# A change to a kernel

A Trainium2 kernel in raw Bass. Each change is traced through the code before it is run; then its result is given, and at the end why.

## The inputs

From the reference program:

~~~python
D_MODEL = 1024
BATCH = 1
SEQ = 256
DEPTH = 2
N_MIXERS = 4
D_FF = 2816
MEM_LEN = 256
X_HEADS = 4
X_HEAD_DIM = 128
X_WIDTH = X_HEADS * X_HEAD_DIM
POOL_WINDOWS = (2, 4, 8, 16)
POOL_GROUPS = len(POOL_WINDOWS)
POOL_GROUP_DIM = D_MODEL // POOL_GROUPS
DIFF_HEAD_DIM = 64
DIFF_HEADS = D_MODEL // (2 * DIFF_HEAD_DIM)
DIFF_QK = DIFF_HEADS * 2 * DIFF_HEAD_DIM
DIFF_V = DIFF_HEADS * 2 * DIFF_HEAD_DIM
Q_BLOCK = 128
MLSTM_HEADS = 4
MLSTM_HEAD_DIM = D_MODEL // MLSTM_HEADS
MLSTM_CONV = 4
MLSTM_CHUNK = 64
GLA_HEADS = 4
GLA_KEY_DIM = D_MODEL // 2 // GLA_HEADS
GLA_VALUE_DIM = D_MODEL // GLA_HEADS
GLA_GATE_RANK = 16
GLA_TAU = 16.0
GLA_CHUNK = 64
NORM_EPS = 1e-6
SUBLN_EPS = 1e-5
POOL_IN = D_MODEL + X_WIDTH
DIFF_IN = 2 * DIFF_QK + DIFF_V + X_WIDTH
MLSTM_IN = 4 * D_MODEL + 2 * MLSTM_HEADS + X_WIDTH
GLA_IN = 2 * GLA_HEADS * GLA_KEY_DIM + 2 * D_MODEL + GLA_GATE_RANK + X_WIDTH
MIX_OUT = D_MODEL + X_WIDTH
DEPTH_2 = 1
N_MEM = 256
NEG_INF = -1e30
def setup_inputs(seed=0):
    out = dict(first_inputs(seed))
    for name, value in second_inputs(seed + 1).items():
        if name != "x":
            out[name + "_2"] = value
    return out
def setup_inputs(seed=0):
    import zlib
    import numpy as np
    out = dict(_drawn_inputs(seed))
    spreads = {}
    factors = {'mem_norm_g': 5.274, 'diff_norm_g': 3.784}
    for name, (base, spread) in spreads.items():
        noise = np.random.default_rng([zlib.crc32(name.encode()), seed]).standard_normal(out[name].shape)
        drawn = base * np.exp(spread * noise) if base else spread * noise
        out[name] = __import__('jax').numpy.asarray(drawn.astype(out[name].dtype))
    for name, factor in factors.items():
        out[name] = (out[name] * factor).astype(out[name].dtype)
    return out
~~~

## The kernel

This version passes the check below. Parts that the changes do not touch are left out, as marked.

~~~python
import math
from contextlib import ExitStack
import numpy as np
import concourse.bass as bass
from concourse import mybir
F32 = mybir.dt.float32
F32R = mybir.dt.float32r
ALU = mybir.AluOpType
ACT = mybir.ActivationFunctionType
AX = mybir.AxisListType
P = 128
D = 1024
S = 256
KT = D // P
# ... lines 15 to 19 left out
RING = 3
# ... lines 21 to 31 left out
GAIN = {name: KT * n for n, name in enumerate(GAINS)}
DIFF_G = KT * len(GAINS)
N_VECS = DIFF_G + 1
TABLES = {}
# ... lines 36 to 42 left out
def tables():
    t = np.zeros((P, N_TABLES), np.float32)
    def put(name, a):
        at, width = TABLES[name]
# ... lines 47 to 83 left out
class Plan:
# ... lines 85 to 94 left out
        self.stat = 0
# ... lines 96 to 99 left out
        self.y_copied = 0
# ... lines 101 to 106 left out
        self.mem = 0
        self.hn = 0
    def add(self, kind, **k):
        k["kind"] = kind
        self.items.append(k)
        return k
# ... lines 113 to 126 left out
    def statistic(self, of, slot):
        self.add("stat", n=self.stat, of=of, slot=slot)
        self.stat += 1
# ... lines 130 to 138 left out
        it = self.add("prep", gain=gain, resid=resid, first=self.acts, acts_free=self.acts_users,
                      x_new=self.x_new, y=self.y, y_chunk=self.y_chunk, x_turned=self.x_turned, n=self.stat,
                      double=double, wait=wait)
# ... lines 142 to 210 left out
    def project(self, source, col, dest, at, of="x"):
# ... lines 212 to 215 left out
    def project_tokens(self, source, col, dest, at, of="x"):
        for k_half in range(2):
            self.chunk("rows_half", (*source, "half", (k_half, col)), e=self.e, k_half=k_half, dest=dest, at=at,
                       of=of, acts=self.acts if of == "x" else self.mem, free=self.bank_free(2))
# ... lines 220 to 306 left out
        self.pl, self.units, self.which = pl, units, which
        self.squared = self.normed = self.split = 0
# ... lines 309 to 324 left out
def make_plan():
    pl = Plan()
# ... lines 327 to 331 left out
        pl.draining = True
        for step in steps:
            assert step() != "blocked"
        pl.draining = False
# ... lines 336 to 363 left out
    pl.draining = True
    while next(ticks, "end") != "end":
        pass
    pl.draining = False
# ... lines 368 to 376 left out
        pl.tile_at[t] = pl.mixed
# ... lines 378 to 414 left out
    pl.ffn("ffn_w_up", "ffn_w_down", (1, 1), [
        lambda: pl.add("load_mem2_tok", c=pl.c),
        lambda: mem_stat(1),
        lambda: pl.spread("mem")])
    pl.prep("both", 0.5, pl.last_down, double=True)
    w = ("w_in_2", 0)
    moba = [unit_of(h, shape=CAUSAL, table="mask", scale=64 ** -0.5, q=("q", h // 2), k=("k", h // 2),
                    rows=(64 * (h % 2), 64 * (h % 2) + 64), v=("v", 64 * h), v_width=64, out="mix",
                    tile=h // 2, out_row=64 * (h % 2)) for h in range(8)]
    ret = [unit_of(h, shape=CAUSAL, table="decay", scale=1.0, q=("k", 4 + h // 2), k=("k", 6 + h // 2),
                   rows=(64 * (h % 2), 64 * (h % 2) + 64), v=("v", 512 + h * P), out="obuf") for h in range(4)]
    ticks = pl.ticks(moba[0:4] + ret + moba[4:8])
    norms = HeadNorms(pl, ret, "ret")
    pl.project(w, 0, "q", 0)
    pl.spread("x")
    pl.project(w, 512, "k", 0)
    pl.rope("q", 0, "moba", pl.read - 1)
    pl.project(w, 1536, "k", 4)
    pl.rope("k", 0, "moba", pl.read - 1)
    pl.ready(moba[0:4])
    pl.project(w, 1792, "k", 6)
    pl.rope("k", 4, "ret", pl.read - 1)
# ... lines 437 to 447 left out
    pl.add("gate_silu", read=pl.read - 1, at=0)
# ... lines 449 to 451 left out
    pl.add("gate_silu", read=pl.read - 1, at=2)
# ... lines 453 to 499 left out
def lay_out_chunk(inputs, source, out):
    name, idx, how, at = source
# ... lines 502 to 509 left out
        out.reshape(P, 4, 512)[...] = v.transpose(1, 0, 2)
    elif how == "cols":
        v = w.reshape(KT, P, -1)[:, :, at:at + COLS].transpose(1, 0, 2)
        out.reshape(P, KT, COLS)[...] = v
    elif how == "rows":
        v = w[2 * P * at:2 * P * (at + 1)].reshape(2, P, D).transpose(1, 0, 2)
        out.reshape(P, 2, D)[...] = v
    else:
        out.reshape(P, 8, COLS)[...] = w.reshape(8, P, COLS).transpose(1, 0, 2)
def build(nc, A, plan):
    items = plan.items
    N = plan.c
    assert len(plan.chunks) == N
    with ExitStack() as ctx:
        def sb(name, shape, dt=F32):
            return ctx.enter_context(nc.sbuf_tensor(name, shape, dt))
        def sem(name):
            return ctx.enter_context(nc.semaphore(name))
        raw = sb("raw", [P, RAW, CHUNK])
        w_hi = sb("w_hi", [P, RING, CHUNK], F32R)
        w_lo = sb("w_lo", [P, RING, CHUNK], F32R)
        x = sb("x_res", [P, 2, D])
        acts_h = sb("acts_h", [P, KT, S], F32R)
        acts_l = sb("acts_l", [P, KT, S], F32R)
        mix_h = sb("mix_h", [P, 12, S], F32R)
        mix_l = sb("mix_l", [P, 12, S], F32R)
        mem_k = sb("mem_k", [P, KT, S])
        mem_v = sb("mem_v", [P, 2, D])
        work = sb("work", [P, 3 * KT * S])
        obuf = sb("obuf", [P, KT, S])
        sq = sb("sq", [P, KT, S])
        four = sb("four", [P, 4, 512])
# ... lines 542 to 548 stand in the diff
        both_g = sb("both_g", [P, KT])
        tabs = sb("tabs", [P, N_TABLES])
        q_t = work[:, 0:KT * S].rearrange("p (k t) -> p k t", t=S)
        k_t = work[:, KT * S:2 * KT * S].rearrange("p (k t) -> p k t", t=S)
# ... lines 553 to 556 left out
        mem_tok = v_t
# ... lines 558 to 562 left out
        dests = {"q": q_t, "k": k_t, "xq": xq, "rg": xq, "mem_k": mem_k[:]}
        tok_dests = {"v": v_t, "mem_v": mem_v[:]}
        mem_sources = {"mem": k_t, "mem2": obuf[:]}
        mem_base = {"mem": MEM_TILE, "mem2": 4}
# ... lines 567 to 569 left out
        rotated = sq[:, 4:6, :]
        unread = [sq[:, 2 * b:2 * b + 2, :].rearrange("p a b -> p (a b)") for b in range(4)]
        p_slots = [four[:, 0, :], four[:, 1, :], sq[:, 6:8, :].rearrange("p a b -> p (a b)")]
        pt_slots = [four[:, 2, :], four[:, 3, :]]
        gate_s = four[:, 0, :].rearrange("p (t f) -> p t f", t=2)
        mid_tok = [four[:, 1 + n, :].rearrange("p (t f) -> p t f", t=2) for n in range(2)]
# ... lines 576 to 581 stand in the diff
        lam_prod = masked[:, 1, 0:128].rearrange("p (a b) -> p a b", a=2)
        def table(name):
            at, width = TABLES[name]
            return tabs[:, at:at + width]
        def gain_col(name, kt):
            if name == "both":
                return both_g[:, kt:kt + 1]
            at = GAIN[name] + kt
            return vecs[:, at:at + 1]
        eps_col = {0: table("eps")[:, 0:1], 1: table("eps")[:, 1:2]}
        ident, ones = table("ident"), table("ones")
        acc_bank = [ctx.enter_context(nc.psum_tensor(f"acc{b}", [P, 512], F32)) for b in range(4)]
        prod_bank = [ctx.enter_context(nc.psum_tensor(f"prod{b}", [P, 512], F32)) for b in range(2)]
        aux = ctx.enter_context(nc.psum_tensor("aux", [P, 512], F32))
        o_bank = ctx.enter_context(nc.psum_tensor("o_bank", [P, 2, S], F32))
        acc = [b[:] for b in acc_bank]
        prod_flat = [b[:] for b in prod_bank]
        prod = [b[:].rearrange("p (a b) -> p a b", a=2) for b in prod_bank]
        score = acc[0:2]
        p_turned = acc[2:4]
# ... lines 602 to 606 left out
        lam_loaded = sem("lam_loaded")
        mem_loaded = sem("mem_loaded")
        mem_tok_loaded = sem("mem_tok_loaded")
        gain_row_loaded = sem("gain_row_loaded")
        hi_done = sem("hi_done")
        lo_done = sem("lo_done")
        chunk_used = sem("chunk_used")
# ... lines 614 to 625 left out
        mem_hi = sem("mem_hi")
        mem_lo = sem("mem_lo")
        y_squared = sem("y_squared")
# ... lines 629 to 636 stand in the diff
        score_done = sem("score_done")
        decayed = sem("decayed")
        max_done = sem("max_done")
# ... lines 640 to 657 left out
        by_name = {"acts_lo": acts_lo, "y_copied": y_copied, "exp_done": exp_done, "decayed": decayed,
# ... lines 659 to 678 left out
        def _(sp):
            weights = A["weights"]
            sp.dma_start(vecs[:], A["vecs"]).then_inc(vecs_loaded, 16)
            sp.dma_start(q_t[:, 0:4], A["x_t"][:, 0:4]).then_inc(xt_loaded[0], 16)
            sp.dma_start(raw[:, 0], weights[0]).then_inc(raw_loaded[0], 16)
            sp.dma_start(q_t[:, 4:8], A["x_t"][:, 4:8]).then_inc(xt_loaded[1], 16)
            sp.dma_start(raw[:, 1], weights[1]).then_inc(raw_loaded[1], 16)
            sp.dma_start(x[:], A["x"]).then_inc(x_loaded, 16)
            sp.dma_start(tabs[:], A["tabs"]).then_inc(tabs_loaded, 16)
# ... lines 688 to 698 left out
            for b in range(4):
                t, cols = piece(b)
                sp.wait_ge(x_new, first + b + 1)
                sp.dma_start(A["out"][:, t, cols], x[:, t, cols]).then_inc(stored, 16)
# ... lines 703 to 716 stand in the diff
                    pool.wait_ge(mixed, it["mixed"])
                    pool.dma_start(obuf[:], A["mem2_t"]).then_inc(mem_loaded, 16)
                elif kind == "second_squares":
                    pool.wait_ge(xf_done, 4)
                    pool.dma_start(grow[:], A["gain_rows"][1]).then_inc(gain_row_loaded, 16)
                elif kind == "post_sums" and it["row"] < 3:
                    pool.wait_ge(y_copied, it["y_copied"] + 4)
                    pool.dma_start(grow[:], A["gain_rows"][it["row"] + 1]).then_inc(gain_row_loaded, 16)
        @block.tensor
        def _(pe):
            seen = {"x": 0, "mem": 0, "mem2": 0}
            pending = []
            def column_passes(out, slot, a, moving_hi, moving_lo, first, last):
                wh, wl = w_hi[:, slot, a:a + P], w_lo[:, slot, a:a + P]
# ... lines 731 to 733 left out
            def token_passes(out, slot, a, still_hi, still_lo, first, last):
                wh, wl = w_hi[:, slot, a:a + 512], w_lo[:, slot, a:a + 512]
# ... lines 736 to 763 left out
            def columns_chunk(it):
                ready, hi, lo, base = operand(it["of"])
                slot, bank = it["c"] % RING, prod[it["e"] % 2]
# ... lines 767 to 776 left out
                mm.then_inc(chunk_used, 1)
            def tokens_chunk(it):
                of = it["of"]
                ready, hi, lo, base = operand(of)
                slot, k_half = it["c"] % RING, it["k_half"]
# ... lines 782 to 797 left out
                mm.then_inc(chunk_used, 1)
            def down_chunk(it):
                slot = it["c"] % RING
                for b in range(4):
# ... lines 802 to 807 left out
                    if b == 3:
                        mm.then_inc(chunk_used, 1)
# ... lines 810 to 819 left out
            def group_chunk(it):
                pe.wait_ge(acts_lo, it["acts"])
                for g in range(4):
# ... lines 823 to 831 left out
                    mm.then_inc(group_done if g < 3 else chunk_used, 1)
# ... lines 833 to 901 left out
            for it in items:
# ... lines 903 to 936 left out
                elif kind == "spread":
                    pe.wait_ge(rstd_done, it["stat"])
# ... lines 939 to 945 left out
                elif kind == "rope":
                    pe.wait_ge(prod_read, it["read"])
                    reader(pe, it["aux_reader"])
                    pe.matmul(aux[:], table("perm_" + it["which"]),
                              dests[it["dest"]][:, it["at"]:it["at"] + 2, :].rearrange("p a b -> p (a b)"),
# ... lines 951 to 957 left out
        def _(act):
            state = {"split": 0, "target": RING}
            def split(c):
                act.wait_ge(raw_loaded[c % RAW], 16 * (c // RAW + 1))
                if c >= RING:
                    act.wait_ge(chunk_used, c - RING + 1)
                act.copy(w_hi[:, c % RING], raw[:, c % RAW]).then_inc(hi_done, 1)
            def flush(upto=None):
                upto = state["target"] if upto is None else upto
                while state["split"] < min(upto, N):
                    split(state["split"])
                    state["split"] += 1
            def square(source, b):
                t, cols = piece(b)
                return act.activation(unread[b], source, ACT.Square, accum_out=ss[:, t, b // 2:b // 2 + 1])
            def acts_pair(it, bank):
                act.wait_ge(x_turned, it["x_turned"] + bank + 1)
                for i in range(2):
                    kt = 2 * bank + i
                    act.activation(acts_h[:, kt], acc[bank][:, i * S:(i + 1) * S], ACT.Copy,
                                   scale=gain_col(it["gain"], kt)).then_inc(acts_hi, 1)
            act.wait_ge(vecs_loaded, 16)
            for it in items:
                kind = it["kind"]
                if kind in ("up", "cols", "rows_half", "down", "group"):
                    flush()
                    if kind == "up" and it["k_half"]:
                        act.wait_ge(rstd_done, it["stat"])
                        for t in range(2):
                            if t:
                                act.wait_ge(chunk_used, it["c"] + 1)
# ... lines 989 to 993 left out
                            act.activation(gate_s[:, t], prod_flat[(it["e"] + t) % 2][:, 0:S], ACT.Silu,
                                           scale=rstd["x"][:, t:t + 1]).then_inc(silu_done, 1)
                    elif kind == "group":
                        for g in range(4):
                            if g < 3:
                                act.wait_ge(group_done, g + 1)
                            else:
                                act.wait_ge(chunk_used, it["c"] + 1)
                            for half in range(2):
                                act.activation(mix_h[:, 2 * g + half], prod[(it["e"] + g) % 2][:, half], ACT.Copy,
                                               scale=gain_col("pool_scale", 2 * g + half)).then_inc(mix_hi, 1)
                    state["target"] = it["c"] + 1 + RING
# ... lines 1006 to 1010 left out
                elif kind == "first_prep":
                    for kt in range(KT):
                        act.wait_ge(xt_loaded[kt // 4], 16)
                        act.activation(acts_h[:, kt], q_t[:, kt], ACT.Copy, scale=gain_col(it["gain"], kt)
                                       ).then_inc(acts_hi, 1)
                        if kt == 3:
                            flush(1)
                    flush(2)
                    act.wait_ge(x_loaded, 16)
                    for b in range(4):
                        t, cols = piece(b)
                        ins = square(x[:, t, cols], b)
                    ins.then_inc(squared, 1)
                    act.wait_ge(tabs_loaded, 16)
                elif kind == "prep":
                    flush(state["target"] - 1)
                    act.wait_ge(chunk_used, it["acts_free"])
                    act.wait_ge(acts_lo, it["first"])
                    for b in (0, 1):
                        act.wait_ge(x_new, it["x_new"] + b + 1)
                        t, cols = piece(b)
                        square(x[:, t, cols], b)
                    acts_pair(it, 0)
                    acts_pair(it, 1)
                    for b in (2, 3):
                        act.wait_ge(x_new, it["x_new"] + b + 1)
                        t, cols = piece(b)
                        ins = square(x[:, t, cols], b)
                    ins.then_inc(squared, 1)
                    acts_pair(it, 2)
                    acts_pair(it, 3)
                elif kind == "second_squares":
                    for b in range(4):
                        act.wait_ge(xf_done, b + 1)
                        t, cols = piece(b)
                        ins = square(x[:, t, cols], b)
                    ins.then_inc(squared, 1)
                elif kind == "post_sums":
                    flush(state["target"] - 1)
                    for b in range(4):
                        if b < 3:
                            act.wait_ge(acc_done, it["y"] + b - 2)
                        else:
                            act.wait_ge(chunk_used, it["y_chunk"])
                        square(acc[b], b).then_inc(y_squared, 1)
                elif kind == "mem_squares":
                    act.wait_ge(mem_tok_loaded, 16 * (it["which"] + 1))
                    for b in range(4):
                        t, cols = piece(b)
                        ins = square(mem_tok[:, t, cols], b)
                    ins.then_inc(squared, 1)
                elif kind == "mem_prep":
                    act.wait_ge(mem_loaded, 16 if it["source"] == "mem" else 32)
                    if it["users"]:
                        act.wait_ge(chunk_used, it["users"])
# ... lines 1066 to 1074 stand in the diff
                elif kind == "tick":
                    if it["T"] and it["T"][0]["table"] != "decay":
                        unit, j = it["T"]
# ... lines 1078 to 1084 left out
                    if it["S"] and it["S"][0]["table"] != "decay":
# ... lines 1086 to 1089 left out
                        for t, (at, width) in enumerate(unit["shape"]):
                            ins = act.activation(p_slots[j % 3][:, at:at + width], src[:, at:at + width], ACT.Exp,
                                                 bias=small[:, j % 3, 2 + t:3 + t], scale=unit["scale"],
                                                 accum_out=small[:, j % 3, 4 + t:5 + t])
                        ins.then_inc(exp_done, 1)
# ... lines 1095 to 1104 left out
                elif kind == "pool_split":
                    act.wait_ge(chunk_used, it["acts_free"])
# ... lines 1107 to 1110 left out
                elif kind == "head_squares":
# ... lines 1112 to 1114 left out
                    act.activation(hn_sq, obuf[:, 2 * pair:2 * pair + 2], ACT.Square).then_inc(hn_squared, 1)
                elif kind == "head_norm":
                    act.wait_ge(aux_done, it["aux"] + 1)
                    act.activation(hn_root.rearrange("p a b -> p (a b)"), aux[:], ACT.Sqrt,
                                   bias=eps_col[1 if it["which"] == "diff" else 0],
                                   scale=1.0 / P).then_inc(hn_rooted, 1)
# ... lines 1121 to 1125 left out
                elif kind == "gate_silu":
                    act.wait_ge(prod_read, it["read"])
                    act.activation(xq[:, it["at"]:it["at"] + 2], xq[:, it["at"]:it["at"] + 2],
                                   ACT.Silu).then_inc(gated, 1)
                elif kind == "lambda":
                    act.wait_ge(lam_part, 1)
# ... lines 1132 to 1138 stand in the diff
                                  ALU.subtract).then_inc(lo_done, 1)
            def flush(upto=None):
                upto = state["target"] if upto is None else upto
                while state["split"] < min(upto, N):
                    split(state["split"])
                    state["split"] += 1
            def own(ins):
# ... lines 1146 to 1156 stand in the diff
                    kt = 2 * bank + i
                    dve.scalar_tensor_tensor(out=acts_l[:, kt], in0=acc[bank][:, i * S:(i + 1) * S],
                                             scalar=gain_col(it["gain"], kt), in1=acts_h[:, kt].bitcast(F32),
                                             op0=ALU.mult, op1=ALU.subtract).then_inc(acts_lo, 1)
            def add_piece(it, b):
                t, cols = piece(b)
                if it["resid"] == "post":
                    dve.scalar_tensor_tensor(out=x[:, t, cols], in0=ybuf[:, t, cols], scalar=rstd["y"][:, t:t + 1],
                                             in1=x[:, t, cols], op0=ALU.mult, op1=ALU.add).then_inc(x_new, 1)
# ... lines 1166 to 1168 left out
                else:
                    dve.wait_ge(chunk_used, it["y_chunk"])
                dve.scalar_tensor_tensor(out=x[:, t, cols], in0=acc[b], scalar=it["resid"], in1=x[:, t, cols],
                                         op0=ALU.mult, op1=ALU.add).then_inc(x_new, 1)
            def weights(it):
# ... lines 1174 to 1176 left out
                if unit["table"] == "decay":
# ... lines 1178 to 1181 left out
                    dve.tensor_tensor(p[:, S:S + P], score[j % 2][:, S:S + P], d[:, 0:P],
                                      ALU.mult).then_inc(decayed, 1)
                else:
                    dve.wait_ge(exp_done, unit["max_n"][comp])
                    own(dve.reciprocal(small[:, j % 3, 6:8], small[:, j % 3, 4:6]))
                    if comp == 0:
                        for t, (at, width) in enumerate(unit["shape"]):
                            ins = dve.tensor_scalar(p[:, at:at + width], p[:, at:at + width],
                                                    small[:, j % 3, 6 + t:7 + t], None, ALU.mult)
                        if last:
                            ins.then_inc(weights_done, 1)
                        else:
                            own(ins)
                    else:
                        own(dve.tensor_scalar(small[:, j % 3, 6:8], small[:, j % 3, 6:8], lam[:, 8:9], None,
                                              ALU.mult))
                        for t, (at, width) in enumerate(unit["shape"]):
                            ins = dve.scalar_tensor_tensor(
# ... lines 1200 to 1202 left out
                        ins.then_inc(weights_done, 1)
            def tick(it):
                if it["S"] and it["S"][0]["table"] != "decay":
# ... lines 1206 to 1213 left out
                    for t, (at, width) in enumerate(unit["shape"]):
                        ins = dve.tensor_reduce(small[:, j % 3, t:t + 1], src[:, at:at + width], AX.X, ALU.max,
                                                negate=True)
                    own(ins)
                    dve.tensor_scalar(small[:, j % 3, 2:4], small[:, j % 3, 0:2], unit["scale"], None,
                                      ALU.mult).then_inc(max_done, 1)
                if it["V"] and it["V"][0]["out"] == "mix":
# ... lines 1221 to 1223 left out
                    for n in range(unit["out_tiles"]):
                        ins = dve.tensor_tensor(mix_l[r0:r1, unit["tile"] + n], o_bank[r0:r1, n],
                                                mix_h[r0:r1, unit["tile"] + n].bitcast(F32), ALU.subtract)
                        ins.then_inc(mixed, 1)
            dve.wait_ge(vecs_loaded, 16)
            own(dve.tensor_tensor(both_g[:], vecs[:, GAIN["final_norm_g"]:GAIN["final_norm_g"] + KT],
                                  vecs[:, GAIN["g_pre_mix"]:GAIN["g_pre_mix"] + KT], ALU.mult))
            for it in items:
                kind = it["kind"]
                if kind in ("up", "cols", "rows_half", "down", "group"):
                    flush()
# ... lines 1235 to 1240 stand in the diff
                                dve.wait_ge(aux_done, it["turned"])
                            dve.scalar_tensor_tensor(
                                out=mid_tok[m % 2][:, t], in0=prod_flat[(it["e"] + t) % 2][:, S:2 * S],
# ... lines 1244 to 1249 stand in the diff
                            else:
                                dve.wait_ge(half_done, it["half"])
                            dve.tensor_scalar(tok_dests[it["dest"]][:, t, it["at"]:it["at"] + 512],
                                              prod_flat[(it["e"] + t) % 2],
                                              rstd["x" if it["of"] == "x" else "mem"][:, t:t + 1], None,
                                              ALU.mult).then_inc(prod_read, 1)
                    elif kind == "cols":
                        dve.wait_ge(rb_done, it["rb"])
                        dve.wait_ge(chunk_used, c + 1)
                        if it["dest"] == "u":
                            out = padded[:, it["at"]:it["at"] + 2, PAD:PAD + S]
                        else:
                            out = dests[it["dest"]][:, it["at"]:it["at"] + 2]
                        dve.tensor_tensor(out, prod[it["e"] % 2],
                                          bcast(rb_of["x" if it["of"] == "x" else "mem"], 2),
                                          ALU.mult).then_inc(prod_read, 1)
                    elif kind == "group":
                        for g in range(4):
                            for half in range(2):
                                tile = 2 * g + half
                                dve.wait_ge(mix_hi, it["mix_hi"] + 2 * g + 2)
                                dve.scalar_tensor_tensor(
                                    out=mix_l[:, tile], in0=prod[(it["e"] + g) % 2][:, half],
                                    scalar=gain_col("pool_scale", tile), in1=mix_h[:, tile].bitcast(F32),
                                    op0=ALU.mult, op1=ALU.subtract).then_inc(mixed, 1)
                    state["target"] = c + 1 + RING
# ... lines 1276 to 1282 left out
                elif kind == "first_prep":
                    for kt in range(KT):
                        dve.wait_ge(acts_hi, kt + 1)
                        dve.scalar_tensor_tensor(out=acts_l[:, kt], in0=q_t[:, kt], scalar=gain_col(it["gain"], kt),
                                                 in1=acts_h[:, kt].bitcast(F32), op0=ALU.mult, op1=ALU.subtract
                                                 ).then_inc(acts_lo, 1)
                        if kt == 3:
                            flush(1)
# ... lines 1291 to 1296 stand in the diff
                        lo_pair(it, 1)
                    else:
                        for b in range(3):
                            add_piece(it, b)
                        lo_pair(it, 0)
# ... lines 1302 to 1308 stand in the diff
                    dve.wait_ge(gain_row_loaded, 16)
                    dve.wait_ge(x_turned, it["x_turned"])
                    for b in range(4):
                        t, cols = piece(b)
                        dve.tensor_tensor(x[:, t, cols], x[:, t, cols], grow[:, cols], ALU.mult).then_inc(xf_done, 1)
                elif kind == "post_sums":
                    dve.wait_ge(gain_row_loaded, 16 * (it["row"] + 1))
                    for b in range(4):
                        t, cols = piece(b)
                        dve.wait_ge(y_squared, it["y_copied"] + b + 1)
                        dve.tensor_tensor(ybuf[:, t, cols], acc[b], grow[:, cols], ALU.mult).then_inc(y_copied, 1)
                elif kind == "mem_prep":
                    for n, (kt, tile) in enumerate(zip(it["kts"], it["tiles"])):
                        dve.wait_ge(mem_hi, it["first"] + n + 1)
                        dve.scalar_tensor_tensor(out=mix_l[:, tile], in0=mem_sources[it["source"]][:, kt],
# ... lines 1324 to 1349 stand in the diff
                                                 scalar=rstd["y"][:, t:t + 1], in1=x[:, t, cols], op0=ALU.mult,
                                                 op1=ALU.add).then_inc(x_new, 1)
                elif kind == "lambda":
                    dve.wait_ge(lam_loaded, 16)
                    own(dve.tensor_tensor(lam_prod, lamb[:, :, 0], lamb[:, :, 1], ALU.mult))
                    dve.tensor_reduce(lam[:, 0:2], lam_prod, AX.X, ALU.add).then_inc(lam_part, 1)
                    dve.wait_ge(lam_part, 2)
                    own(dve.tensor_tensor(lam[:, 4:5], lam[:, 3:4], lam[:, 2:3], ALU.subtract))
                    own(dve.tensor_scalar(lam[:, 8:9], lam[:, 4:5], -LAM_INIT, None, ALU.add))
                    own(dve.tensor_scalar(lam[:, 9:10], vecs[:, DIFF_G:DIFF_G + 1], 1.0 - LAM_INIT, None,
                                          ALU.mult))
# ... lines 1361 to 1364 left out
                elif kind == "rope":
                    dve.wait_ge(aux_done, it["aux"] + 1)
                    t = dests[it["dest"]][:, it["at"]:it["at"] + 2]
                    rot = rotated
                    own(dve.tensor_tensor(rot, aux[:].rearrange("p (a b) -> p a b", a=2),
                                          bcast(table("sin_" + it["which"]), 2), ALU.mult))
                    own(dve.tensor_tensor(t, t, bcast(table("cos_" + it["which"]), 2), ALU.mult))
                    dve.tensor_tensor(t, t, rot, ALU.add).then_inc(roped, 1)
# ... lines 1373 to 1403 left out
                elif kind == "head_norm":
# ... lines 1405 to 1409 left out
                    if it["which"] == "diff":
                        dve.scalar_tensor_tensor(out=hn_on, in0=src, scalar=lam[:, 9:10], in1=r, op0=ALU.mult,
                                                 op1=ALU.mult).then_inc(hn_scaled, 1)
# ... lines 1413 to 1420 left out
                        tile = HN_TILE[it["which"]] + 2 * pair + n
# ... lines 1422 to 1424 left out
def number(plan):
    plan.score_reader, plan.o_reader, plan.squares = {}, {}, {}
    aux_reader = None
    late_readers = []
    n = dict(acc_turned=0, decay=0, o_copied=0, rope=0, max=0, turned=0, o_hi=0, mix_hi=0, mixed=0, hn=0, half=0,
             row=0, squared=0)
    last_stat = {}
    mid_aux = {}
    spreads = [it for it in plan.items if it["kind"] == "spread"]
    for it in plan.items:
        kind = it["kind"]
        if kind == "tick":
            if it["S"]:
# ... lines 1438 to 1442 left out
                else:
                    n["decay"] += 1
                    unit["d"] = n["decay"]
                    plan.score_reader[j] = ("decayed", n["decay"])
                if j in plan.late_steps:
                    late_readers = late_readers[-1:] + [plan.score_reader[j]]
# ... lines 1449 to 1455 left out
            if it["V"]:
                unit = it["V"][0]
                if unit["out"] == "mix":
# ... lines 1459 to 1461 left out
                    plan.o_reader[unit["u"]] = ("mixed", n["mixed"])
                else:
                    n["o_copied"] += 1
                    plan.o_reader[unit["u"]] = ("o_copied", n["o_copied"])
        elif kind == "stat":
# ... lines 1467 to 1472 stand in the diff
        elif kind == "turn_mid":
            mid_aux[it["m"]] = it["aux"] + 1
# ... lines 1475 to 1482 left out
        elif kind == "post_sums":
            n["row"] += 1
            it["row"] = n["row"]
# ... lines 1486 to 1500 left out
        elif kind == "cols":
            slot = "x" if it["of"] == "x" else "mem"
            it["rb"] = next(s["n"] + 1 for s in spreads if s["slot"] == slot and s["stat"] >= last_stat[slot])
        elif kind == "down":
            it["t"] = n["acc_turned"]
        if kind in ("up", "rows_half"):
# ... lines 1507 to 1514 stand in the diff
        if kind in ("cols", "rows_half", "group", "up"):
            it["late_readers"], late_readers = late_readers, []
    assert n["mixed"] == plan.mixed
def kernel(**inputs):
# ... lines 1519 to 1521 left out
    plan = make_plan()
    number(plan)
    weights = np.empty((plan.c, P, CHUNK), np.float32)
    for n, source in enumerate(plan.chunks):
        lay_out_chunk(inputs, source, weights[n])
    g = inputs["norm_g"]
    gains = {f"norm_g{i}{j}": g[i, j] for i in range(2) for j in range(3)}
    gains.update(mem_norm_g=inputs["mem_norm_g"], pool_scale=inputs["pool_scale"][0],
                 final_norm_g=inputs["final_norm_g"])
# ... lines 1531 to 1535 left out
    rows = np.ascontiguousarray(np.broadcast_to(rows[:, None, :], (4, P, D)))
# ... lines 1537 to 1542 left out
    A = {k: nc.dram_tensor(f"in_{k}_dram", a.shape, F32, kind="ExternalInput").ap() for k, a in arrays.items()}
    A["out"] = nc.dram_tensor("out_dram", (P, 2, D), F32, kind="ExternalOutput").ap()
# ... lines 1545 to 1548 left out
~~~

## The check

Each version is built for the chip and then run in the instruction-level simulator with its race detector on. The run must end, and the outputs must be finite and agree with the reference within bounds. A version can fail by a data race, a semaphore race, a deadlock, NaN or inf, wrong values, a read of memory that it has not written, or a refusal by the build. The simulator fills memory that was never written with NaN and refuses most reads of bytes that still belong to an earlier tile.

## Change 1, to the kernel above

~~~diff
--- before.py
+++ after.py
@@ -542,7 +542,7 @@
         masked = sb("masked", [P, 2, 384])
         grow = sb("grow", [P, D])
         rb = sb("rb", [P, 2, S])
-        stats = sb("stats", [P, 16])
+        stats = sb("stats", [P, 18])
         small = sb("small", [P, 3, 8])
         lam = sb("lam", [P, 12])
         vecs = sb("vecs", [P, N_VECS])
@@ -576,6 +576,7 @@
         ss = stats[:, 0:4].rearrange("p (t h) -> p t h", t=2)
         ms = stats[:, 4:6]
         root = stats[:, 6:8]
+        minus_half = stats[:, 16:18]
         rstd = {"x": stats[:, 8:10], "mem": stats[:, 10:12], "one": stats[:, 12:14], "y": stats[:, 14:16]}
         rb_of = {"x": rb[:, 0], "mem": rb[:, 1]}
         lamb = masked[:, 0, 0:256].rearrange("p (a b c) -> p a b c", a=2, b=2)
@@ -629,8 +630,7 @@
         y_copied = sem("y_copied")
         xf_done = sem("xf_done")
         squared = sem("squared")
-        ms_done = sem("ms_done")
-        rooted = sem("rooted")
+        pool_step = sem("pool_step")
         rstd_done = sem("rstd_done")
         rb_done = sem("rb_done")
         aux_done = sem("aux_done")
@@ -703,14 +703,39 @@
             sp.wait_ge(stored, 64)
         @block.gpsimd
         def _(pool):
-            pool.wait_ge(chunk_used, 1)
-            pool.dma_start(lamb, A["lambda"]).then_inc(lam_loaded, 16)
-            pool.dma_start(k_t, A["mem_t"]).then_inc(mem_loaded, 16)
-            pool.dma_start(mem_tok, A["mem"]).then_inc(mem_tok_loaded, 16)
-            pool.dma_start(grow[:], A["gain_rows"][0]).then_inc(gain_row_loaded, 16)
+            state = {"own": 0}
+            def own(ins):
+                ins.then_inc(pool_step, 1)
+                state["own"] += 1
+                pool.wait_ge(pool_step, state["own"])
+            def statistic(it):
+                n, r = it["n"], rstd[it["slot"]]
+                if it["of"] == "y":
+                    pool.wait_ge(y_squared, it["y_squared"])
+                else:
+                    pool.wait_ge(squared, plan.squares[n])
+                own(pool.tensor_tensor(ms, ss[:, :, 0], ss[:, :, 1], ALU.add))
+                if it["of"] == "xf":
+                    own(pool.tensor_tensor(ms, ms, rstd["one"], ALU.mult))
+                    own(pool.tensor_tensor(ms, ms, rstd["one"], ALU.mult))
+                own(pool.tensor_scalar(root, ms, 1.0 / D, 1e-6, ALU.mult, ALU.add))
+                if it["of"] == "xf":
+                    own(pool.tensor_tensor(root, root, minus_half, ALU.pow))
+                    pool.tensor_tensor(r, root, rstd["one"], ALU.mult).then_inc(rstd_done, 1)
+                else:
+                    pool.tensor_tensor(r, root, minus_half, ALU.pow).then_inc(rstd_done, 1)
+            own(pool.memset(minus_half, -0.5))
             for it in items:
                 kind = it["kind"]
-                if kind == "load_mem2_tok":
+                if kind == "stat":
+                    statistic(it)
+                    if it["n"] == 0:
+                        pool.wait_ge(chunk_used, 1)
+                        pool.dma_start(lamb, A["lambda"]).then_inc(lam_loaded, 16)
+                        pool.dma_start(k_t, A["mem_t"]).then_inc(mem_loaded, 16)
+                        pool.dma_start(mem_tok, A["mem"]).then_inc(mem_tok_loaded, 16)
+                        pool.dma_start(grow[:], A["gain_rows"][0]).then_inc(gain_row_loaded, 16)
+                elif kind == "load_mem2_tok":
                     pool.wait_ge(chunk_used, it["c"])
                     pool.dma_start(mem_tok, A["mem2"]).then_inc(mem_tok_loaded, 16)
                 elif kind == "load_mem2":
@@ -1066,9 +1091,6 @@
                     for kt, tile in zip(it["kts"], it["tiles"]):
                         act.activation(mix_h[:, tile], mem_sources[it["source"]][:, kt], ACT.Copy,
                                        scale=gain_col(it["gain"], kt)).then_inc(mem_hi, 1)
-                elif kind == "stat":
-                    act.wait_ge(ms_done, it["n"] + 1)
-                    act.activation(root, ms, ACT.Sqrt, bias=eps_col[0], scale=1.0 / D).then_inc(rooted, 1)
                 elif kind == "spread":
                     act.wait_ge(aux_done, it["aux"] + 1)
                     act.copy(rb_of[it["slot"]], aux[:, 0:S]).then_inc(rb_done, 1)
@@ -1132,7 +1154,7 @@
                     act.activation(lam[:, 2:4], lam[:, 0:2], ACT.Exp).then_inc(lam_part, 1)
         @block.vector
         def _(dve):
-            state = {"split": 0, "target": RING, "own": 0, "ms": 0}
+            state = {"split": 0, "target": RING, "own": 0}
             def split(c):
                 dve.wait_ge(hi_done, c + 1)
                 dve.tensor_tensor(w_lo[:, c % RING], raw[:, c % RAW], w_hi[:, c % RING].bitcast(F32),
@@ -1146,11 +1168,6 @@
                 ins.then_inc(dve_step, 1)
                 state["own"] += 1
                 dve.wait_ge(dve_step, state["own"])
-            def mean_square(n):
-                if plan.squares[n]:
-                    dve.wait_ge(squared, plan.squares[n])
-                dve.tensor_tensor(ms, ss[:, :, 0], ss[:, :, 1], ALU.add).then_inc(ms_done, 1)
-                state["ms"] = n + 1
             def lo_pair(it, bank):
                 dve.wait_ge(acts_hi, it["first"] + 2 * bank + 2)
                 for i in range(2):
@@ -1235,6 +1252,7 @@
                     c = it["c"]
                     if kind == "up" and it["k_half"]:
                         m = it["m"]
+                        dve.wait_ge(rstd_done, it["stat"])
                         for t in range(2):
                             dve.wait_ge(silu_done, 2 * m + t + 1)
                             if m >= 2 and t == 0:
@@ -1244,6 +1262,7 @@
                                 scalar=rstd["x"][:, t:t + 1], in1=gate_s[:, t], op0=ALU.mult, op1=ALU.mult
                             ).then_inc(mid_done, 1)
                     elif kind == "rows_half" and it["k_half"]:
+                        dve.wait_ge(rstd_done, it["stat"])
                         for t in range(2):
                             if t:
                                 dve.wait_ge(chunk_used, c + 1)
@@ -1291,6 +1310,7 @@
                     flush(2)
                 elif kind == "prep":
                     if it["resid"] == "post":
+                        dve.wait_ge(rstd_done, it["n"])
                         for b in range(4):
                             add_piece(it, b)
                         lo_pair(it, 0)
@@ -1302,7 +1322,6 @@
                         lo_pair(it, 1)
                         add_piece(it, 3)
                     flush(state["target"] - 1)
-                    mean_square(it["n"])
                     lo_pair(it, 2)
                     lo_pair(it, 3)
                 elif kind == "second_squares":
@@ -1324,26 +1343,14 @@
                                                  scalar=gain_col(it["gain"], kt), in1=mix_h[:, tile].bitcast(F32),
                                                  op0=ALU.mult, op1=ALU.subtract).then_inc(mem_lo, 1)
                 elif kind == "stat":
-                    r = rstd[it["slot"]]
                     if it["of"] == "xf":
-                        dve.wait_ge(squared, plan.squares[it["n"]])
-                        own(dve.tensor_tensor(ms, ss[:, :, 0], ss[:, :, 1], ALU.add))
-                        own(dve.tensor_tensor(ms, ms, rstd["one"], ALU.mult))
-                        dve.tensor_tensor(ms, ms, rstd["one"], ALU.mult).then_inc(ms_done, 1)
-                        dve.wait_ge(rooted, it["n"] + 1)
-                        own(dve.reciprocal(r, root))
-                        dve.tensor_tensor(r, r, rstd["one"], ALU.mult).then_inc(rstd_done, 1)
-                        dve.wait_ge(rstd_done, it["n"] + 1)
+                        dve.wait_ge(xf_done, 4)
+                        dve.wait_ge(rstd_done, it["n"])
                         for t in range(2):
                             ins = dve.tensor_scalar(x[:, t], x[:, t], rstd["one"][:, t:t + 1], None, ALU.mult)
                         own(ins)
-                    else:
-                        if state["ms"] <= it["n"]:
-                            mean_square(it["n"])
-                        dve.wait_ge(rooted, it["n"] + 1)
-                        dve.reciprocal(r, root).then_inc(rstd_done, 1)
-                        dve.wait_ge(rstd_done, it["n"] + 1)
                 elif kind == "store":
+                    dve.wait_ge(rstd_done, plan.stat)
                     for b in range(4):
                         t, cols = piece(b)
                         dve.scalar_tensor_tensor(out=x[:, t, cols], in0=ybuf[:, t, cols],
@@ -1467,6 +1474,8 @@
             last_stat[it["slot"]] = it["n"] + 1
             if it["of"] != "y":
                 n["squared"] += 1
+            else:
+                it["y_squared"] = 4 * n["row"]
             plan.squares[it["n"]] = n["squared"] if it["of"] != "y" else None
         elif kind == "spread":
             it["aux_reader"], aux_reader = aux_reader, ("rb_done", it["n"] + 1)
@@ -1507,8 +1516,8 @@
             if it["k_half"]:
                 n["half"] += 1
                 it["half"] = n["half"]
+            it["stat"] = last_stat["x" if it["of"] == "x" else "mem"]
             if kind == "up":
-                it["stat"] = last_stat["x"]
                 if it["k_half"] and it["m"] >= 2:
                     it["turned"] = mid_aux[it["m"] - 2]
         it["late_readers"] = []
~~~

### Trace

1. The diff in order.
 - `stats` grows from 16 to 18 columns, and `minus_half = stats[:, 16:18]` is new.
 - Semaphores `ms_done` and `rooted` go, and `pool_step` comes.
 - The gpsimd block gains `own`, `statistic`, a memset and a `stat` branch. Its four opening DMAs move to after statistic 0.
 - ScalarE loses its `stat` branch, which waited on `ms_done` and wrote `root`.
 - VectorE loses `mean_square` and the `squared` waits. It gains `rstd_done` waits in `up`, `rows_half`, post `prep`, `stat` and `store`.
 - `number` adds `y_squared = 4 * n["row"]` and sets `stat` on `rows_half` as well as `up`.

2. Space and first writes. `stats` grows by 8 bytes per partition, which is negligible. `minus_half` has one writer, `own(pool.memset(minus_half, -0.5))`. It increments `pool_step` to 1 and waits for 1, so every later `pow` reads landed bytes. `ms` and `root` are now written only by the pool, each before its read, with `own` between. The Trainium skill's GPSIMD page warns that consecutive Pool instructions do not order the cores; `own` waits anyway on each intermediate.

3. Operands. All pool operands are slices of `stats` in SBUF, so the ban on GpSimd touching PSUM is not met. `ALU.pow` on [P, 2] with two tensor inputs is new here. The Trainium skill does not say whether GpSimd accepts that operation, so some doubt remains. Arithmetically, (ms/1024 + 1e-6)^-0.5 equals the former reciprocal of the square root. In the `xf` case, ms times `one` twice and the final product with `one` keep the old formula.

4. Semaphore counts. `rstd_done` is incremented once per statistic, always by the pool, in order n = 0, 1, 2. A consumer waiting for `last_stat` = n + 1 therefore meets the right one. Post `prep` waits for `it["n"]`, the count of statistics before it, which includes the y statistic just made. For the y statistic, the first `post_sums` gives row 1, so `y_squared` = 4. ScalarE increments four times per `post_sums`, which agrees. The third gives 12. `store` waits for `plan.stat`, the total. `pool_step` has a single incrementer and a single waiter.

5. Moved DMAs. Statistic 0 waits for `squared` >= 1, which ScalarE gives in `first_prep` after `x_loaded`. The pool then waits for `chunk_used` 1 and loads `k_t`, `mem_tok` and `grow`. Does the later issue block ScalarE? The `first_prep` squares need none of these loads, so no cycle appears there.

6. `ss` reuse between statistics 0 and the first memory one. ScalarE's `mem_squares` writes `ss` through `accum_out`. It first waits for `mem_tok_loaded` 16. That DMA is issued after `own(pool.tensor_tensor(ms, ss...))` has completed, so the pool's read is ordered before the overwrite. This one closes.

7. `ss` reuse around the second memory statistic. `load_mem2_tok` is issued by the pool after earlier statistics in item order, so ScalarE's `mem_squares` is held in the same way. Afterwards `pl.spread("mem")` makes the TensorE wait for `rstd_done`. The prep that follows squares x only after `x_new`, which VectorE gives from the down accumulation. That chain closes where the spread precedes the last down chunk, as the list order suggests.

8. The double prep, `pl.prep("both", 0.5, pl.last_down, double=True)`. It needs the statistic in slot `one`, then `second_squares`, then the `xf` statistic. Take n for the `one` statistic and n + 1 for `xf`; the exact plan lines are left out. ScalarE's prep ends with `ins.then_inc(squared, 1)` and two `acts_pair` calls. Formerly its `stat` branch then waited on `ms_done`, so `ss` had been read before its next write. Now ScalarE goes straight to `second_squares`, waiting only on `xf_done`.

9. What holds `xf_done` back? VectorE's `second_squares` waits for `gain_row_loaded` 16 (the row loaded long before) and `x_turned`, then multiplies x by `grow` and increments. None of these depends on the pool's `ms` add for statistic n. VectorE's own `stat` branch for a non-`xf` statistic is now empty. So ScalarE's `accum_out=ss[:, t, ...]` and the pool's `own(pool.tensor_tensor(ms, ss[:, :, 0], ss[:, :, 1], ALU.add))` have no path between them. ScalarE may replace the first sums before the pool reads them. Both engines run their own streams, and the Trainium skill's architecture page says they meet only through semaphores.

10. The x tile in the `xf` statistic. After `second_squares`, VectorE reaches:
 `dve.wait_ge(xf_done, 4)`
 `dve.wait_ge(rstd_done, it["n"])`
 and then writes `x[:, t]` scaled by `rstd["one"]`. The first wait counts VectorE's own four increments. The second, with `it["n"]` = n + 1, is met once statistic n (`one`) is done. Neither waits for ScalarE's squares of x. The removed line `dve.wait_ge(squared, plan.squares[it["n"]])` was the one that did.

11. Run by hand: VectorE gives `xf_done` 1 to 4. ScalarE takes four `square(x[:, t, cols], b)` reads, each following one count. Meanwhile the pool finishes statistic n, whose input `squared` was raised before. VectorE is then free to write `x[:, 0]` while ScalarE reads pieces of x. Could a hidden order help through `hi_done` or a chunk item between the two items? No printed line puts one there, and `statistic` is naturally added right after the squares. The read and the write therefore overlap unordered, a write after a read on another engine.

12. Other moved reads. ScalarE's `up` already waits for `rstd_done`, and VectorE now waits in `up` and `rows_half` too. `cols` goes through `rb_done`. Post `prep` and `store` have their own waits, so the rstd readers are covered.

13. Weighing. Two unordered pairs stand in the double prep: x (ScalarE read, VectorE write) and `ss` (pool read, ScalarE write). Neither depends on a rare schedule for a race detector that judges by semaphore paths. Wrong sums would follow only later. Refusal of `pow` on the pool is a smaller possibility. The forecast is a data race.

Verdict before the run: it fails with a data race (chance of passing: 5 in 100).

### Result

The version failed with a data race.

~~~text
RaceCondition: Single-core race (core 0)
WRITE(stats) without proper synchronization with prior op READ(stats) which is Pool instruction #36, but this WRITE is only synchronized with Pool instructions through #35.
Prior Instruction I-168 :  PL TensorTensor wait:S[squared]>=9 out=[dt.float32@stats_set+4:[[18, 128], [1, 2]]] in=[dt.float32@stats_set:[[18, 128], [2, 2]], dt.float32@stats_set+1:[[18, 128], [2, 2]]] op=AluOpType.add  update:S[pool_step]++1
Current Instruction I-9814 : ACT Activation wait:S[xf_done]>=1 out=[dt.float32@sq_set:[[2048, 128], [1, 512]], dt.float32@stats_set:[[18, 128], [1, 1]]] in=[dt.float32@x_res_set:[[2048, 128], [1, 512]], 0, 1, 0] func=ActivationFunctionType.Square 
~~~

## Trying a fix

Step 9 found it: Pool #36, I-168 (`squared` >= 9), reads `stats`; ScalarE's I-9814, holding only `xf_done` >= 1, overwrites it. Step 10's missing `squared` wait is restored too. `ybuf` before `store` likewise lost VectorE's round trip through `ms_done` and `rooted`; it gets a `y_copied` wait.

~~~diff
--- before.py
+++ after.py
@@ -1066,4 +1066,5 @@
                     acts_pair(it, 3)
                 elif kind == "second_squares":
+                    act.wait_ge(rstd_done, next(s["n"] for s in items if s["kind"] == "stat" and s["of"] == "xf"))
                     for b in range(4):
                         act.wait_ge(xf_done, b + 1)
@@ -1337,4 +1338,5 @@
                         dve.wait_ge(y_squared, it["y_copied"] + b + 1)
                         dve.tensor_tensor(ybuf[:, t, cols], acc[b], grow[:, cols], ALU.mult).then_inc(y_copied, 1)
+                    dve.wait_ge(y_copied, it["y_copied"] + 4)
                 elif kind == "mem_prep":
                     for n, (kt, tile) in enumerate(zip(it["kts"], it["tiles"])):
@@ -1346,4 +1348,5 @@
                     if it["of"] == "xf":
                         dve.wait_ge(xf_done, 4)
+                        dve.wait_ge(squared, plan.squares[it["n"]])
                         dve.wait_ge(rstd_done, it["n"])
                         for t in range(2):
~~~

The number of the `xf` statistic equals the count of statistics before it, so ScalarE starts its second squares after the pool has read `ss`. VectorE scales `x` only after those squares, and reads `ybuf` only after its four writes. No wait closes a cycle: statistic `one` needs only the earlier squares. The remaining risk is a lost ordering in the second block, which the first run never reached, or in left-out lines. Chance of passing: 80 in 100.

The patched version passed the check.

It was not run on a chip. The `rstd_done` wait cures the reported fault. It gives up an overlap: ScalarE's second squares now wait for the whole `one` statistic, although only its first add reads `ss`. No run tested the `squared` and `y_copied` waits alone. The latter adds nothing for `row` 1 and 2, where the pool already waits on `y_copied` before the y statistic.

## Why change 1 failed

The deciding rule is that engines meet only through semaphores, from the Trainium skill's architecture page, which calls unsynchronised access a real hazard. Before the change, ScalarE's wait on `ms_done` in its `stat` branch protected `ss`: the sums had been read before ScalarE went on to the next squares. A chip run could therefore take wrong sums; not run.

The trace in hindsight. The forecast of a data race was right. Steps 8 and 9 decided it. Steps 7, 8 and 11 lean on left-out plan lines.

The write to x in steps 10 and 11 was not reported, since the run stopped at the `ss` pair; the patched version restores its `squared` wait. Step 12 looked at the rstd readers and missed that `store` reads `ybuf` with no wait on VectorE's last `y_copied`; the pool waits on it only for `row` < 3. The plan lines that set the order of the last `post_sums`, its statistic and `store` are left out, so this too leans on them. The patched version adds that wait in `post_sums`. Its Pool `pow` lines remain and passed, which settles step 3's doubt for build and simulator.

To carry over. When work moves to another engine, check for each removed wait which later reads and writes, of any buffer, it had ordered, and whether another path still orders them. Here `ms_done` had held back the next squares into `ss`.
